# A change to a kernel

A Trainium2 kernel in Tile. Each change is traced through the code before it is run; then its result is given, and at the end why.

## The inputs

From the reference program:

~~~python
D_MODEL = 1024
BATCH = 1
SEQ = 2048
DEPTH = 1
HEAD_DIM = 64
BRANCH_WIDTH = D_MODEL // 2
DIFF_HEADS = BRANCH_WIDTH // (2 * HEAD_DIM)
DIFF_VDIM = 2 * HEAD_DIM
FOX_HEADS = BRANCH_WIDTH // HEAD_DIM
DIL_HEADS = BRANCH_WIDTH // HEAD_DIM
DIL_PATTERNS = ((128, 1), (512, 4), (2048, 16))
N_BRANCHES = 3
Q_BLOCK = 128
RMS_EPS = 1e-6
ALIBI_MAX_EXP = 8.0
kernel_name = "hybrid_diff_fox_dilated_gated_block"
_SPLITS = (
    ("diff_q", 2 * DIFF_HEADS * HEAD_DIM), ("diff_k", 2 * DIFF_HEADS * HEAD_DIM),
    ("diff_v", DIFF_HEADS * DIFF_VDIM), ("diff_z", BRANCH_WIDTH),
    ("fox_q", FOX_HEADS * HEAD_DIM), ("fox_k", FOX_HEADS * HEAD_DIM),
    ("fox_v", FOX_HEADS * HEAD_DIM), ("fox_f", FOX_HEADS), ("fox_z", BRANCH_WIDTH),
    ("dil_q", DIL_HEADS * HEAD_DIM), ("dil_k", DIL_HEADS * HEAD_DIM),
    ("dil_v", DIL_HEADS * HEAD_DIM), ("dil_z", BRANCH_WIDTH),
    ("merge_g", N_BRANCHES * D_MODEL),
)
_NAMES = [n for n, _ in _SPLITS]
def setup_inputs(seed: int = 0) -> dict:
    key = jax.random.key(seed)
    ks = jax.random.split(key, 10)
    f32 = jnp.float32
    x = jax.random.normal(ks[0], (BATCH, SEQ, D_MODEL), f32)
    norm_g = 1.0 + 0.05 * jax.random.normal(ks[1], (DEPTH, D_MODEL), f32)
    w_in = jax.random.normal(ks[2], (DEPTH, D_MODEL, IN_WIDTH), f32) * D_MODEL ** -0.5
    fox_fb = jax.random.uniform(ks[3], (DEPTH, FOX_HEADS), f32, minval=1.0, maxval=4.0)
    diff_lam = 0.1 * jax.random.normal(ks[4], (DEPTH, 4, HEAD_DIM), f32)
    diff_norm_g = 1.0 + 0.05 * jax.random.normal(ks[5], (DEPTH, DIFF_HEADS * DIFF_VDIM), f32)
    w_branch = jax.random.normal(ks[6], (DEPTH, N_BRANCHES, BRANCH_WIDTH, D_MODEL), f32) * BRANCH_WIDTH ** -0.5
    w_out = jax.random.normal(ks[7], (DEPTH, D_MODEL, D_MODEL), f32) * D_MODEL ** -0.5
    final_g = 1.0 + 0.05 * jax.random.normal(ks[8], (D_MODEL,), f32)
    return {"x": x, "norm_g": norm_g, "w_in": w_in, "fox_fb": fox_fb, "diff_lam": diff_lam,
            "diff_norm_g": diff_norm_g, "w_branch": w_branch, "w_out": w_out, "final_g": final_g}
def setup_inputs(seed=0):
    import zlib
    import numpy as np
    out = dict(_drawn_inputs(seed))
    spreads = {}
    factors = {'diff_lam': 29.441, 'diff_norm_g': 4.491}
    for name, (base, spread) in spreads.items():
        noise = np.random.default_rng([zlib.crc32(name.encode()), seed]).standard_normal(out[name].shape)
        drawn = base * np.exp(spread * noise) if base else spread * noise
        out[name] = __import__('jax').numpy.asarray(drawn.astype(out[name].dtype))
    for name, factor in factors.items():
        out[name] = (out[name] * factor).astype(out[name].dtype)
    return out
~~~

## The kernel

This version passes the check below. Parts that the changes do not touch are left out, as marked.

~~~python
import math
from contextlib import ExitStack
import concourse.bass as bass
import concourse.tile as tile
from concourse import mybir
from concourse.masks import make_identity
from concourse._compat import with_exitstack
F16 = mybir.dt.float16
BF16 = mybir.dt.bfloat16
F32 = mybir.dt.float32
I32 = mybir.dt.int32
AF = mybir.ActivationFunctionType
ALU = mybir.AluOpType
AX = mybir.AxisListType
PSUM = bass.MemoryType.PSUM
DRAM = bass.MemoryType.DRAM
P = 128
S = 2048
NB = S // P
D = 1024
KC = D // P
HD = 64
EXPMASK = 0x7F800000
LAM_INIT = 0.8 - 0.6 * math.exp(0.0)
EPS = 1e-6
QSH = 2.0 ** -22
NEG = -1e36
DILS = (1, 4, 16)
OFF_DQ, OFF_DK, OFF_DV, OFF_DZ = 0, 512, 1024, 1536
OFF_FQ, OFF_FK, OFF_FV, OFF_FF, OFF_FZ = 2048, 2560, 3072, 3584, 3592
OFF_LQ, OFF_LK, OFF_LV, OFF_LZ = 4104, 4616, 5128, 5640
OFF_G = 6152
E_SLOTS = 6
V_SLOTS = 5
LAG = 2
ET_SLOTS = 4
def slices(start, step, n):
    return slice(start, start + step * (n - 1) + 1, step)
def run_all(gen):
    for _ in gen:
        pass
class Filler:
    def __init__(self):
        self.queue = []
        self.credit = 0.0
    def add(self, gen):
        self.queue.append(gen)
    def step(self):
        while self.queue:
            try:
                c = next(self.queue[0])
            except StopIteration:
                self.queue.pop(0)
                continue
            return c
        return None
    def pump(self, ns):
        self.credit += ns
        while self.credit > 0:
            c = self.step()
            if c is None or c < 0:
                self.credit = 0.0
                return
            self.credit -= c
    def drain(self):
        while self.queue:
            c = self.step()
            assert c is None or c >= 0
        self.credit = 0.0
@with_exitstack
# ... lines 71 to 83 left out
):
    nc = tc.nc
    V, A, G, T, Q = nc.vector, nc.scalar, nc.gpsimd, nc.tensor, nc.sync
# ... lines 87 to 89 left out
    cp = ctx.enter_context(tc.tile_pool(name="cp", bufs=1))
    st = ctx.enter_context(tc.tile_pool(name="st", bufs=4))
    dr = ctx.enter_context(tc.tile_pool(name="dr", bufs=1, space=DRAM))
    ps_tr = ctx.enter_context(tc.tile_pool(name="ps_tr", bufs=1, space=PSUM))
    ps_dn = ctx.enter_context(tc.tile_pool(name="ps_dn", bufs=2, space=PSUM))
    ident = cp.tile([P, P], F32, name="ident")
    make_identity(nc, ident)
    uTd = [dr.tile([P, 2, S], F16, name=f"uTd{i}") for i in range(12)]
    su = cp.tile([P, 12], F32, name="su")
    def pow2_floor(dst, src):
        V.tensor_single_scalar(dst.bitcast(I32), src.bitcast(I32), EXPMASK, op=ALU.bitwise_and)
    def pow2_over(dst, E, k):
        V.tensor_scalar(dst, E, 2.0 ** -k, None, op0=ALU.mult)
        V.reciprocal(dst, dst)
        V.tensor_scalar(dst, dst, 1.5, None, op0=ALU.mult)
        pow2_floor(dst, dst)
    def global_pow2(col, name):
        pb = ps_tr.tile([P, 512], F32, tag="tr", name=f"pb_{name}")
        T.transpose(pb[:, :P], col.to_broadcast([P, P]), ident)
        E = st.tile([P, 1], F32, tag="gp", name=f"E_{name}")
        V.tensor_reduce(E, pb[:, :P], axis=AX.X, op=ALU.max)
        V.tensor_scalar(E, E, 1e-30, None, op0=ALU.max)
        pow2_floor(E, E)
        return E
    def rsqrt_refined(dst, ms, name, w):
        s = st.tile([P, 16], F32, tag="rq1", name=f"rs_{name}", bufs=2)[:, :w]
        t = st.tile([P, 16], F32, tag="rq2", name=f"rt_{name}", bufs=2)[:, :w]
        A.activation(s, ms, AF.Sqrt)
        V.reciprocal(dst, s)
        V.tensor_scalar(t, ms, 3e38, None, op0=ALU.min)
        V.tensor_mul(t, t, dst)
        V.tensor_mul(t, t, dst)
        V.tensor_scalar(t, t, -0.5, 1.5, op0=ALU.mult, op1=ALU.add)
        V.tensor_mul(dst, dst, t)
    sgx = ExitStack()
    xpool = sgx.enter_context(tc.tile_pool(name="xpool", bufs=1))
    xT = [[xpool.tile([P, KC, 512], F16, tag=f"xT{i}_{tg}", name=f"xT{i}_{tg}") for tg in range(4)] for i in range(2)]
    mn = ExitStack()
    big = mn.enter_context(tc.tile_pool(name="big", bufs=1))
    ps_sc = mn.enter_context(tc.tile_pool(name="ps_sc", bufs=3, space=PSUM))
    ps_po = mn.enter_context(tc.tile_pool(name="ps_po", bufs=2, space=PSUM))
    def e_tile(name, shape=(P, 1024), dt=F32):
        return big.tile(list(shape), dt, tag="e", name=name, bufs=E_SLOTS)
    def bl_tile(name):
        return big.tile([P, 256], F32, tag="bl", name=name, bufs=2)
    def q2_tile(name, dt=F16):
        return big.tile([P, 512], dt, tag="q2", name=name, bufs=4)
    def bias_tile(name, shape=(P, S), dt=F32):
        return big.tile(list(shape), dt, tag="bias", name=name, bufs=2)
    def t_tile(name):
        return big.tile([P, 8, P], F16, tag="eT", name=name, bufs=ET_SLOTS)
    def split_tile(name):
        return big.tile([P, 2, 512], F16, tag="eT", name=name, bufs=ET_SLOTS)
    def v_tile(name, shape):
        return big.tile(list(shape), F16, tag="v", name=name, bufs=V_SLOTS)
    def sg_tile(name):
        return big.tile([P, 512], F32, tag="eT", name=name, bufs=ET_SLOTS)
    def yz_tile(name):
        return big.tile([P, NB, P], F32, tag="yz", name=name, bufs=3)
    def o_tile(name):
        return big.tile([P, 132], F32, tag="otmp", name=name, bufs=4)[:, :P]
    def tr_bank(name):
        return ps_tr.tile([P, 512], F32, tag="tr", name=name)
    def dn_bank(name):
        return ps_dn.tile([P, 512], F32, tag="dn", name=name)
    def sc_bank(name):
        return ps_sc.tile([P, 512], F32, tag="sc", name=name)
    def po_bank(name):
        return ps_po.tile([P, 512], F32, tag="po", name=name)
    def st1(tag, name, w=1, bufs=4):
        return st.tile([P, w], F32, tag=tag, name=name, bufs=bufs)
    gx = cp.tile([P, KC], F32, name="gx")
    ixs = cp.tile([P, 1], F32, name="ixs")
    g8 = e_tile("g8")[:KC, :P]
    Q.dma_start(g8, norm_g.rearrange("o (k p) -> (o k) p", p=P))
    pb = ps_tr.tile([P, 512], F32, tag="tr", name="pb_g")
    T.transpose(pb[:, :KC], g8, ident[:KC, :KC])
    V.tensor_copy(gx, pb[:, :KC])
    gm = st.tile([P, 1], F32, tag="gm", name="gm")
    V.tensor_reduce(gm, gx, axis=AX.X, op=ALU.max, apply_absolute_value=True)
    Eg = global_pow2(gm, "g")
    isg = st.tile([P, 1], F32, tag="gm", name="isg")
    pow2_over(isg, Eg, 9)
    V.tensor_scalar(gx, gx, isg, None, op0=ALU.mult)
    V.tensor_scalar(ixs, Eg, 2.0 ** -9, None, op0=ALU.mult)
    def abs_max(t, name):
        part = st1("am4", f"amp_{name}", 4, 2)
        am = st1("gm", f"am_{name}")
        f = t.rearrange("p k c -> p (k c)")
        for i in range(4):
            V.tensor_reduce(part[:, i:i + 1], f[:, 512 * i:512 * i + 512], axis=AX.X, op=ALU.max, apply_absolute_value=True)
            yield 1000
        V.tensor_reduce(am, part, axis=AX.X, op=ALU.max)
        return am
    def prep(pieces, name):
        stg = big.tile([P, KC, 256], F32, tag="stg", name=f"stg_{name}", bufs=1)
# ... lines 186 to 191 left out
        E = global_pow2(am, name)
        sw = st1("sw", f"sw_{name}", 1, 2)
        pow2_over(sw, E, 13)
        wt = big.tile([P, 2, KC, 256], F16, tag="w", name=f"w_{name}", bufs=2)
# ... lines 196 to 206 left out
    def mm_steps(dst, pairs, ns, per):
        n = len(pairs)
        for i, (l, r) in enumerate(pairs):
            T.matmul(dst, l, r, start=(i == 0), stop=(i == n - 1))
            if (i + 1) % per == 0 or i == n - 1:
                yield ns * per
    def mm_all(dst, pairs):
        n = len(pairs)
        for i, (l, r) in enumerate(pairs):
            T.matmul(dst, l, r, start=(i == 0), stop=(i == n - 1))
    def proj_unit(gr, j, tgs=range(4)):
        name = f"{gr['n']}_{j}"
        wt = gr["wqk"]
        if gr["stk"][j] is None:
            gr["stk"][j] = big.tile([P, 2, S], F16, tag="stk", name=f"stk_{name}", bufs=3)
        stack = gr["stk"][j]
        for tg in tgs:
# ... lines 224 to 235 left out
    def new_group(g):
        br, i = divmod(g, 4)
        return {"n": f"g{g}", "br": br, "i": i, "stk": [None, None], "g": g, "vdone": 0, "v": [None] * 4}
    def prep_qk(gr):
        br, i = gr["br"], gr["i"]
# ... lines 241 to 245 left out
        b = cp.tile([P, 4], F32, tag="cst", name=f"c_{gr['n']}", bufs=3)
# ... lines 247 to 251 left out
    def prep_vz(gr):
        br, i = gr["br"], gr["i"]
        v0, z0 = ((OFF_DV, OFF_DZ), (OFF_FV, OFF_FZ), (OFF_LV, OFF_LZ))[br]
        gr["wvz"], zs = yield from prep([(v0 + P * i, P), (z0 + P * i, P)], gr["n"] + "vz")
        b = cp.tile([P, 3], F32, tag="cv", name=f"cv_{gr['n']}", bufs=3)
        V.tensor_scalar(b[:, 0:1], zs, 2.0 ** 22, None, op0=ALU.mult)
        pow2_over(b[:, 1:2], zs, -8)
        V.tensor_copy(b[:, 2:3], zs)
        gr["dv"], gr["idv"], gr["zs"] = b[:, 0:1], b[:, 1:2], b[:, 2:3]
    def tok_proj(pd, wt, off, t4):
        for b in range(4):
            prs = []
            for k in range(KC):
                wh = wt[:, 0, k, off:off + P]
                wl = wt[:, 1, k, off:off + P]
                xh = xT[0][t4][:, k, P * b:P * b + P]
                xl = xT[1][t4][:, k, P * b:P * b + P]
                prs += [(xh, wh), (xh, wl), (xl, wh)]
            yield from mm_steps(pd[:, P * b:P * b + P], prs, 56, 24)
    def fill_v(gr, tgs=range(4)):
        if gr["br"] == 2 and "vd" not in gr:
            gr["vd"] = dr.tile([S, 2 * P], F16, tag="vd", name=f"vd_{gr['n']}", bufs=2)
# ... lines 274 to 284 left out
    def fill_z(gr):
        z = yz_tile(f"z_{gr['n']}")
        gr["z"] = z
        for t4 in range(4):
            pd = dn_bank(f"pz_{gr['n']}_{t4}")
            yield from tok_proj(pd, gr["wvz"], P, t4)
            A.activation(z[:, 4 * t4:4 * t4 + 4].rearrange("p b c -> p (b c)"), pd, AF.Copy, scale=gr["zs"])
    nlam = cp.tile([P, 1], F32, name="nlam")
    lamA = cp.tile([P, 1], F32, name="lamA")
    iA = cp.tile([P, 1], F32, name="iA")
    def setup_lam():
        dl = e_tile("dl")[:, :256].rearrange("p (a c) -> p a c", a=4)
        Q.dma_start(dl, diff_lam.to_broadcast([P, 4, HD]))
        pr = e_tile("dlp")[:, :128].rearrange("p (a c) -> p a c", a=2)
        for a in range(2):
            V.tensor_mul(pr[:, a], dl[:, 2 * a], dl[:, 2 * a + 1])
        s = st1("lam", "lam_s", 2, 1)
        V.tensor_reduce(s, pr, axis=AX.X, op=ALU.add)
# ... lines 303 to 305 left out
        V.tensor_scalar(lam, lam, LAM_INIT, None, op0=ALU.add)
# ... lines 307 to 310 left out
        pow2_floor(ab, ab)
        pow2_over(lamA, ab, -11)
        V.tensor_scalar(iA, ab, 2.0 ** 11, None, op0=ALU.mult)
    def x_phase(tg):
        xb = []
        ms = st1("xms", f"xms{tg}", 4, 2)
        for b in range(4):
            t = e_tile(f"xb{tg}_{b}")
            r = (4 * tg + b) * P
            Q.dma_start(t, x2[r:r + P])
            junk = bias_tile(f"xj{tg}_{b}")
            A.activation(junk[:, :D], t, AF.Square, accum_out=ms[:, b:b + 1])
            xb.append(t)
        rs = st1("xrs", f"xrs{tg}", 4, 2)
        V.tensor_scalar(ms, ms, 1.0 / D, EPS, op0=ALU.mult, op1=ALU.add)
        rsqrt_refined(rs, ms, f"x{tg}", 4)
        for b in range(4):
            V.tensor_scalar(xb[b], xb[b], rs[:, b:b + 1], None, op0=ALU.mult)
        for k in range(KC):
            pt = tr_bank(f"px{tg}_{k}")
            for b in range(4):
                T.transpose(pt[:, P * b:P * b + P], xb[b][:, P * k:P * k + P], ident)
            hi = xT[0][tg][:, k]
            A.activation(hi, pt, AF.Copy, scale=gx[:, k:k + 1])
            V.scalar_tensor_tensor(xT[1][tg][:, k], pt, gx[:, k:k + 1], hi, op0=ALU.mult, op1=ALU.subtract)
    def scores(gr, u, q2s, qsl, ps, ksl):
        stk = gr["stk"][u]
        T.matmul(ps, stk[:, 0, qsl], stk[:, 1, ksl], start=True, stop=False)
        T.matmul(ps, q2s, stk[:, 1, ksl], start=False, stop=True)
    def make_q2(gr, u, i):
        stk = gr["stk"][u]
        t = q2_tile(f"q2_{gr['n']}_{u}_{i}")
        ts = slice(512 * i, 512 * i + 512)
        Q.dma_start(t[0:64], stk[64:128, 0, ts])
        Q.dma_start(t[64:128], stk[0:64, 0, ts])
        return t
    def softmax_rows(gr, u, q2, qb, bias_of, diag, den_of, name):
        n = qb + 1
        nk = n * P
        nch = (n + 3) // 4
        qsl = slice(P * qb, P * qb + P)
        off = P * (qb % 4)
        pm = st1("pm", f"pm_{name}", 5)
        np_ = 0
        et = [e_tile(f"e_{name}_{i}") for i in range((nk + 1023) // 1024)]
        for ch in range(nch):
            w = min(512, nk - 512 * ch)
            ps = sc_bank(f"s_{name}_{ch}")
            scores(gr, u, q2[:, off:off + P], qsl, ps[:, :w], slice(512 * ch, 512 * ch + w))
            o = 512 * (ch % 2)
            segs = [(0, w, bias_of(512 * ch, w))]
            if diag is not None and ch == nch - 1:
                segs = [(w - P, P, diag)]
                if w > P:
                    segs.append((0, w - P, bias_of(512 * ch, w - P)))
            for a, sw, b in segs:
                V.tensor_tensor_reduce(out=et[ch // 2][:, o + a:o + a + sw], in0=ps[:, a:a + sw], in1=b, scale=1.0, scalar=-3e38,
                                       op0=ALU.add, op1=ALU.max, accum_out=pm[:, np_:np_ + 1])
                np_ += 1
            yield
        nm = st1("nm", f"nm_{name}")
        if np_ > 1:
            V.tensor_reduce(nm, pm[:, :np_], axis=AX.X, op=ALU.max)
            V.tensor_mul(nm, nm, gr["nc"])
        else:
            V.tensor_mul(nm, pm[:, 0:1], gr["nc"])
        for i, e in enumerate(et):
            w = min(1024, nk - 1024 * i)
            A.activation(e[:, :w], e[:, :w], AF.Exp, bias=nm, scale=gr["c"], accum_out=den_of(i))
        return et
    def pv_mm(po, eh, el, lh, hh, first, last):
        T.matmul(po, eh, lh, start=first, stop=False)
        T.matmul(po, eh, hh, start=False, stop=False)
        T.matmul(po, el, hh, start=False, stop=last)
    def to_halves(ets, n, scale, name):
        hs = []
        for i, e in enumerate(ets):
            w = min(1024, n * P - 1024 * i)
            h = e_tile(f"h_{name}_{i}", (P, 2048), F16)
            for o in range(0, w, 512):
                cw = min(512, w - o)
                hi = h[:, 2 * o:2 * o + cw]
                A.activation(hi, e[:, o:o + cw], AF.Copy, scale=scale)
                V.scalar_tensor_tensor(h[:, 2 * o + cw:2 * o + 2 * cw], e[:, o:o + cw], scale, hi, op0=ALU.mult, op1=ALU.subtract)
            hs.append(h)
        return hs
    def transposed_pv(hs, n, dd, vsel, name, fin):
        nch = (n + 3) // 4
        box = {}
        def pv(ch, eh):
            if ch == 0:
                box["po"] = po_bank(f"po_{name}")
            po = box["po"][:, :dd]
            nb = min(4, n - 4 * ch)
            for b in range(nb):
                kb = 4 * ch + b
                lh, hh = vsel(kb)
                pv_mm(po, eh[:, b], eh[:, nb + b], lh, hh, kb == 0, kb == n - 1)
            if ch == nch - 1:
                fin(po)
        for ch in range(nch):
            w = min(4, n - 4 * ch) * P
            eh = t_tile(f"eT_{name}_{ch}")
            o = 1024 * (ch % 2)
            Q.dma_start_transpose(eh[:, 0:2 * w // P], hs[ch // 2][:, o:o + 2 * w])
            pvq.append(lambda ch=ch, eh=eh: pv(ch, eh))
            yield
    def prologue_diff(gr):
        h = gr["i"]
        bias = bias_tile(f"bias_{gr['n']}")
        gr["bias"] = bias
        G.iota(bias, pattern=[[1, S]], base=-(S - P), channel_multiplier=-1, allow_small_or_imprecise_dtypes=True)
        bs = st1("gm", f"bs_{gr['n']}")
        V.tensor_scalar(bs, gr["ic"], 2.0 ** (-2 * (h + 1)), None, op0=ALU.mult)
        A.activation(bias, bias, AF.Copy, scale=bs)
        G.affine_select(out=bias[:, S - P:], in_=bias[:, S - P:], pattern=[[-1, P]], compare_op=ALU.is_ge, fill=NEG, base=0, channel_multiplier=1)
        yield 100
    def jobs_diff(gr):
        bias = gr["bias"]
        rO = cp.tile([P, NB, 2], F32, tag="rO", name=f"rO_{gr['n']}", bufs=2)
        y = yz_tile(f"y_{gr['n']}")
        ssq = cp.tile([P, NB], F32, tag="ssq", name=f"ssq_{gr['n']}", bufs=2)
        gr["y"], gr["ssq"], gr["rO"] = y, ssq, rO
        q2 = [None, None]
        def job(qb):
            n = qb + 1
            nk = n * P
            name = f"{gr['n']}_{qb}"
            hold = {}
            def S_():
                if qb % 4 == 0:
                    for u in range(2):
                        q2[u] = make_q2(gr, u, qb // 4)
                es = []
                ne = (n + 7) // 8
                den = st.tile([P, 2, 2], F32, tag="den", name=f"den_{name}")
                for u in range(2):
                    et = yield from softmax_rows(
                        gr, u, q2[u], qb, lambda a, w: bias[:, S - P - P * qb + a:S - P - P * qb + a + w], None,
                        lambda i: den[:, i, u:u + 1], f"{gr['n']}_{u}_{qb}")
                    es.append(et)
                a = st1("aa", f"a_{name}")
                if ne > 1:
                    V.tensor_add(den[:, 0], den[:, 0], den[:, 1])
                V.reciprocal(rO[:, qb], den[:, 0])
                V.tensor_mul(a, den[:, 0, 0:1], nlam)
                V.tensor_mul(a, a, rO[:, qb, 1:2])
                for i in range(len(es[0])):
                    w = min(1024, nk - 1024 * i)
                    V.scalar_tensor_tensor(es[0][i][:, :w], es[1][i][:, :w], a, es[0][i][:, :w], op0=ALU.mult, op1=ALU.add)
                hold["e"] = to_halves(es[0], n, lamA, name)
            def T_():
                def fin(po):
                    A.activation(y[:, qb], po, AF.Copy)
                    A.activation(o_tile(f"ot_{name}"), y[:, qb], AF.Square, accum_out=ssq[:, qb:qb + 1])
                yield from transposed_pv(hold["e"], n, P, lambda kb: (gr["v"][kb // 4][:, kb % 4, 0:P], gr["v"][kb // 4][:, kb % 4, P:2 * P]), name, fin)
            ne = (n + 7) // 8
            nch = (n + 3) // 4
            return {"S": S_, "T": T_, "eS": 2 * ne, "eT": ne, "nS": 2 * nch, "nT": nch, "v": n, "cost": n * (2 * 2 * 56 + 109 + 165)}
        return [job(qb) for qb in range(NB)]
    def post_diff(gr):
        y, z = gr["y"], gr["z"]
# ... lines 473 to 490 left out
    cs = cp.tile([P, NB, 8], F32, name="cs")
    def fill_f():
        ft = e_tile("ft")
        stg = ft[:, 0:64].rearrange("p (k c) -> p k c", c=8)
# ... lines 495 to 499 left out
        V.tensor_reduce(am, stg, axis=AX.XY, op=ALU.max, apply_absolute_value=True)
        yield 1000
        E = global_pow2(am, "f")
# ... lines 503 to 511 left out
        for tb in range(NB):
# ... lines 513 to 528 left out
        A.activation(w, w, AF.Exp, scale=-1.0)
        V.tensor_scalar(z, w, 2.0, None, op0=ALU.add)
# ... lines 531 to 538 left out
        V.tensor_scalar(f, f, 0.0, None, op0=ALU.min)
# ... lines 540 to 556 left out
    def build_R(gr, u):
        h = 2 * gr["i"] + u
        if u == 0:
            nic = cp.tile([P, 1], F32, tag="nic", name=f"nic_{gr['n']}", bufs=2)
# ... lines 561 to 563 left out
        R = bias_tile(f"R_{gr['n']}_{u}")
        gr["R"][u] = R
        for c4 in range(4):
            pt = tr_bank(f"pR_{gr['n']}_{u}_{c4}")
            for b in range(4):
                T.transpose(pt[:, P * b:P * b + P], cs[:, 4 * c4 + b, h:h + 1].to_broadcast([P, P]), ident)
            A.activation(R[:, 512 * c4:512 * c4 + 512], pt, AF.Copy, scale=gr["nic"])
            yield 436
    def prologue_fox(gr):
        yield from build_R(gr, 0)
    def jobs_fox(gr):
        y = yz_tile(f"y_{gr['n']}")
        dn = cp.tile([P, NB, 2, 2], F32, tag="gst", name=f"dn_{gr['n']}", bufs=2)
        gr["y"], gr["dn"] = y, dn
        G.memset(dn, 0.0)
        q2 = [None, None]
        def job(u, qb):
            n = qb + 1
            name = f"{gr['n']}_{u}_{qb}"
            hold = {}
            def S_():
                if u == 1 and qb == 0:
                    yield from build_R(gr, 1)
                R = gr["R"][u]
                if qb % 4 == 0:
                    q2[u] = make_q2(gr, u, qb // 4)
                bl = bl_tile(f"bl_{name}")[:, :P]
                G.affine_select(out=bl, in_=R[:, P * qb:P * qb + P], pattern=[[-1, P]], compare_op=ALU.is_ge, fill=NEG,
                                base=0, channel_multiplier=1)
                es = yield from softmax_rows(
                    gr, u, q2[u], qb, lambda a, w: R[:, a:a + w], bl,
                    lambda i: dn[:, qb, u, i:i + 1], name)
                hold["e"] = to_halves(es, n, 2.0 ** 14, name)
            def T_():
                def vsel(kb):
                    vb = gr["v"][kb // 4][:, kb % 4]
                    return vb[:, HD * u:HD * u + HD], vb[:, P + HD * u:P + HD * u + HD]
                def fin(po):
                    A.activation(y[:, qb, HD * u:HD * u + HD], po, AF.Copy)
                yield from transposed_pv(hold["e"], n, HD, vsel, name, fin)
            ne = (n + 7) // 8
            nch = (n + 3) // 4
            return {"S": S_, "T": T_, "eS": ne, "eT": ne, "nS": nch + (4 if u == 1 and qb == 0 else 0), "nT": nch, "v": n,
                    "cost": n * (2 * 56 + 109 + 86)}
        return [job(u, qb) for u in range(2) for qb in range(NB)]
    def post_fox(gr):
        y, dn = gr["y"], gr["dn"]
        r = st1("pf", f"pf_{gr['n']}", 2 * NB, 2)
        V.tensor_reduce(r, dn.rearrange("p b u e -> p (b u) e"), axis=AX.X, op=ALU.add)
        V.reciprocal(r, r)
        yv = y.rearrange("p b (u c) -> p (b u) c", u=2)
        for i in range(4):
            sl = slice(8 * i, 8 * i + 8)
            G.tensor_tensor(yv[:, sl], yv[:, sl], r[:, sl].unsqueeze(2).to_broadcast([P, 8, HD]), op=ALU.mult)
            yield 1200
    def prologue_dil(gr):
        i = gr["i"]
        q2 = []
        for u in range(2):
            t = e_tile(f"q2_{gr['n']}_{u}", (P, S), F16)
            Q.dma_start(t[0:64], gr["stk"][u][64:128, 0])
            Q.dma_start(t[64:128], gr["stk"][u][0:64, 0])
            q2.append(t)
        gr["q2"] = q2
        bt = {}
# ... lines 629 to 641 left out
    def load_v_dil(gr):
        gr["vp"] = [None, None, None]
        for p in (1, 2):
            d = DILS[p]
            vt = bias_tile(f"v{p}_{gr['n']}", (P, NB, 2 * P), F16)
            Q.dma_start(vt.rearrange("p (r j) c -> p r j c", r=d), gr["vd"].rearrange("(j i r) c -> i r j c", i=P, r=d))
            gr["vp"][p] = vt
        yield 100
    def jobs_dil(gr):
        y = yz_tile(f"y_{gr['n']}")
        s1 = cp.tile([P, NB, 4], F32, tag="gst", name=f"s1_{gr['n']}", bufs=2)
        gr["y"], gr["s1"] = y, s1
        od = [None] + [dr.tile([S, 132], F32, tag=f"od{p}", name=f"od{p}_{gr['n']}", bufs=2) for p in (1, 2)]
        gr["od"] = od
        bt, q2 = gr["bt"], gr["q2"]
        def job(p, b0):
# ... lines 658 to 660 left out
            name = f"{gr['n']}_{p}_{b0}"
            kn = 1 if j == 0 else 2
            w = P * kn
            q0 = d * P * j + r_
            k0 = q0 - d * P * (kn - 1)
            hold = {}
            def S_():
                ps = sc_bank(f"s_{name}")
                e = e_tile(f"e_{name}")
                if p == 0:
                    dst, sm = y[:, b0], s1[:, b0]
                else:
                    ro = big.tile([P, 132], F32, tag="otmp", name=f"ro_{name}", bufs=4)
                    dst, sm = ro[:, :P], ro[:, P:]
                    hold["ro"] = ro
                hold["dst"] = dst
                nm = st1("nm2", f"nm_{name}", 2)
                for u in range(2):
                    scores(gr, u, q2[u][:, slices(q0, d, P)], slices(q0, d, P), ps[:, 256 * u:256 * u + w], slices(k0, d, w))
                for u in range(2):
                    V.tensor_tensor_reduce(out=e[:, 256 * u:256 * u + w], in0=ps[:, 256 * u:256 * u + w], in1=bt[p, u][:, 256 - w:256],
                                           scale=1.0, scalar=-3e38, op0=ALU.add, op1=ALU.max, accum_out=sm[:, u:u + 1])
                V.tensor_mul(nm, sm[:, 0:2], gr["nc"].to_broadcast([P, 2]))
                for u in range(2):
                    A.activation(e[:, 256 * u:256 * u + w], e[:, 256 * u:256 * u + w], AF.Exp, bias=nm[:, u:u + 1], scale=gr["c"],
                                 accum_out=sm[:, 2 + u:3 + u])
                if w < 256:
                    e3 = e[:, :512].rearrange("p (u c) -> p u c", u=2)[:, :, :w]
                else:
                    e3 = e[:, :512]
                hv = e[:, 512:].bitcast(F16)
                hi, lo = hv[:, 0:2 * w], hv[:, 2 * w:4 * w]
                if w < 256:
                    hi, lo = (t.rearrange("p (u c) -> p u c", u=2) for t in (hi, lo))
                A.activation(hi, e3, AF.Copy, scale=2.0 ** 14)
                V.scalar_tensor_tensor(lo, e3, 2.0 ** 14, hi, op0=ALU.mult, op1=ALU.subtract)
                hold["h"] = hv[:, 0:4 * w]
                yield
            def T_():
                eh = t_tile(f"eT_{name}")
                Q.dma_start_transpose(eh[:, 0:4 * kn], hold["h"])
                def pv():
                    po = po_bank(f"po_{name}")
                    for u in range(2):
                        for b in range(kn):
                            vb = r_ * nj + j - (kn - 1) + b
                            vv = gr["v"][vb // 4][:, vb % 4] if p == 0 else gr["vp"][p][:, vb]
                            pv_mm(po[:, HD * u:HD * u + HD], eh[:, kn * u + b], eh[:, kn * (2 + u) + b],
                                  vv[:, HD * u:HD * u + HD], vv[:, P + HD * u:P + HD * u + HD], b == 0, b == kn - 1)
                    A.activation(hold["dst"], po[:, :P], AF.Copy)
                    if p > 0:
                        Q.dma_start(od[p].rearrange("(j i r) c -> r j i c", i=P, r=d)[r_, j], hold["ro"])
                pvq.append(pv)
                yield
            return {"S": S_, "T": T_, "eS": 1, "eT": 1, "nS": 1, "nT": 1, "v": b0 + 1 if p == 0 else NB, "cost": 2 * kn * (2 * 56 + 109 + 86)}
        return [job(p, b0) for p in range(3) for b0 in range(NB)]
    def post_dil(gr):
# ... lines 718 to 723 left out
        mx = st.tile([P, NB, 2], F32, tag="mx", name=f"mx_{n}", bufs=1)
        w = st.tile([P, 3, NB, 2], F32, tag="wc", name=f"wc_{n}", bufs=1)
# ... lines 726 to 730 left out
        A.activation(w, w, AF.Exp, scale=gr["c"])
# ... lines 732 to 750 left out
    def post(gr):
# ... lines 752 to 766 left out
        E = global_pow2(am, "u" + n)
# ... lines 768 to 770 left out
        if gr["br"] == 0:
            V.tensor_copy(sg_, s)
        else:
            V.tensor_mul(sg_, s, gr["idv"])
        yield 1500
        for t4 in range(4):
# ... lines 777 to 779 left out
            ut = split_tile(f"uT_{n}_{t4}")
            A.activation(ut[:, 0], pt, AF.Copy, scale=s)
            V.scalar_tensor_tensor(ut[:, 1], pt, s, ut[:, 0], op0=ALU.mult, op1=ALU.subtract)
            Q.dma_start(uTd[gr["g"]][:, :, 512 * t4:512 * t4 + 512], ut)
            yield 1000
    groups = [new_group(g) for g in range(12)]
    prologues = (prologue_diff, prologue_fox, prologue_dil)
    jobmakers = (jobs_diff, jobs_fox, jobs_dil)
    fl = Filler()
    def gate(gr):
        while not gr.get("Sdone"):
            yield -1
    pvq = []
    def drive(gr, cap, limit, total_fill):
        jobs = jobmakers[gr["br"]](gr)
        wts = [jb["cost"] + 1500 for jb in jobs]
        tw = sum(wts)
        nxt = 0
        for i, jb in enumerate(jobs):
            gens = []
            while nxt < len(jobs):
                held = sum(jobs[k]["eT"] for k in range(i, nxt))
                if nxt > i and (nxt - i > limit or held + jobs[nxt]["eS"] > cap):
                    break
                gens.append(nxt)
                if nxt == i:
                    for _ in jobs[nxt]["S"]():
                        fl.pump(300)
                    gens.pop()
                nxt += 1
            sN = sum(jobs[k]["nS"] for k in gens)
            tN = jb["nT"]
            while gr["vdone"] < jb["v"]:
                c = fl.step()
                assert c is not None and c >= 0, (gr["n"], i)
            def schain():
                for k in gens:
                    yield from jobs[k]["S"]()
            def tstep():
                if next(tg_, 0) is None:
                    while len(pvq) > LAG:
                        pvq.pop(0)()
                    return True
                return False
            ev = [(0.55 * k / max(sN, 1), 0) for k in range(sN)] + [(0.1 + 0.9 * k / tN, 1) for k in range(tN)]
            ev.sort()
            sg, tg_ = schain(), jb["T"]()
            share = total_fill * wts[i] / tw
            prev = 0.0
            for pos, kind in ev + [(1.0, 2)]:
                fl.pump(share * (pos - prev))
                prev = pos
                if kind == 0:
                    next(sg, None)
                elif kind == 1:
                    tstep()
            run_all(sg)
            while tstep():
                pass
            if nxt == len(jobs):
                gr["Sdone"] = True
        while pvq:
            pvq.pop(0)()
    def tail_step(gen):
        for _ in gen:
            yield 1500
    acc = [None] * KC
# ... lines 847 to 849 left out
    Dall = cp.tile([P, 3 * KC], F32, name="Dall")
    sm = cp.tile([P, KC], F32, name="sm")
# ... lines 852 to 854 left out
    def make_acc(fb):
        tag, bufs = (("stk", 3), ("bias", 2), ("yz", 3))[0 if fb < 3 else 1 if fb < 5 else 2]
        t = big.tile([P, S], F32, tag=tag, name=f"acc{fb}", bufs=bufs)
        acc[fb] = t
        accv[fb] = t.bitcast(F16).rearrange("p (t two) -> p t two", two=2)
    def make_rat(br):
        smin = st1("smin", f"smin{br}", 1, 2)
        V.tensor_reduce(smin, su[:, 4 * br:4 * br + 4], axis=AX.X, op=ALU.min)
        rat = st1("rat", f"rat{br}", 5, 3)
        pow2_over(rat[:, 0:4], su[:, 4 * br:4 * br + 4], 0)
        V.tensor_scalar(rat[:, 0:4], rat[:, 0:4], smin, None, op0=ALU.mult)
        pow2_over(rat[:, 4:5], smin, 0)
        rats[br] = rat
    def load_u(br, tg):
        ts = slice(512 * tg, 512 * tg + 512)
        if tg < 3:
            for h in range(2):
                t = e_tile(f"u{br}_{tg}_{h}", (P, 2, 2, 512), F16)
                for k in range(2):
                    Q.dma_start(t[:, k], uTd[4 * br + 2 * h + k][:, :, ts])
                    us[br, tg, 2 * h + k] = t[:, k]
        else:
            for k in range(4):
                t = v_tile(f"u{br}_{tg}_{k}", (P, 2, 512))
                Q.dma_start(t, uTd[4 * br + k][:, :, ts])
                us[br, tg, k] = t
    def tail_load(i):
        br, fb = seq[i]
        stg = big.tile([P, 12, P], F32, tag="stg", name=f"sg_{br}_{fb}", bufs=1)
        c0 = OFF_G + D * br + P * fb
        Q.dma_start(stg[:, 0:8], w2[:, c0:c0 + P].rearrange("(k p) c -> p k c", p=P))
        Q.dma_start(stg[:, 8:12], w_branch[0, br, :, P * fb:P * fb + P].rearrange("(k p) c -> p k c", p=P))
        loaded[i] = stg
    def tail_conv(i):
        br, fb = seq[i]
        if rats[br] is None:
            make_rat(br)
        stg = loaded.pop(i)
        name = f"{br}_{fb}"
        am = st1("am2", f"am_{name}", 5, 2)
        sf = stg.rearrange("p k c -> p (k c)")
        for h in range(3):
            V.tensor_reduce(am[:, h:h + 1], sf[:, 512 * h:512 * h + 512], axis=AX.X, op=ALU.max, apply_absolute_value=True)
        V.tensor_max(am[:, 0:1], am[:, 0:1], am[:, 1:2])
        yield
# ... lines 900 to 913 left out
        wt = big.tile([P, 2, 12, P], F16, tag="w", name=f"wt_{name}", bufs=2)
# ... lines 915 to 924 left out
    def gate_mm(i, tg):
        br, fb = seq[i]
        wt = conv[i][0]
        pg = dn_bank(f"pg_{br}_{fb}_{tg}")
        prs = []
        for k in range(KC):
            prs += [(wt[:, 0, k], xT[0][tg][:, k]), (wt[:, 0, k], xT[1][tg][:, k]), (wt[:, 1, k], xT[0][tg][:, k])]
        yield from mm_steps(pg, prs, 216, 6)
        return pg
    def gate_raw(i):
        br, fb = seq[i]
        make_acc(fb)
        for tg in range(4):
            pg = yield from gate_mm(i, tg)
            A.activation(acc[fb][:, 512 * tg:512 * tg + 512], pg, AF.Copy, scale=conv[i][1])
    def gate_sig(i, tg):
        br, fb = seq[i]
# ... lines 942 to 951 left out
        sg = acc[fb][:, ts] if br == 0 else sg_tile(f"sgm_{br}_{fb}_{tg}")
        A.activation(sg, pg, AF.Sigmoid, scale=conv[i][1])
        return sg
    def branch(i, tg, sg):
        br, fb = seq[i]
        wt, gds, bds = conv[i]
# ... lines 958 to 964 left out
        V.scalar_tensor_tensor(sg, pb_, bds, sg, op0=ALU.mult, op1=ALU.mult)
# ... lines 966 to 971 left out
    orat = cp.tile([P, KC + 2], F32, name="orat")
    ods = cp.tile([P, 4], F32, name="ods")
    wo = [None] * 4
    def out_prep(c):
        if c == 0:
            V.tensor_reduce(orat[:, KC + 1:], sm, axis=AX.X, op=ALU.min)
            pow2_over(orat[:, 0:KC], sm, 0)
            V.tensor_scalar(orat[:, 0:KC], orat[:, 0:KC], orat[:, KC + 1:], None, op0=ALU.mult)
            pow2_over(orat[:, KC:KC + 1], orat[:, KC + 1:], 0)
        stg = xpool.tile([P, KC, 256], F32, tag=f"xT1_{c}", name=f"so_{c}")
        Q.dma_start(stg, w_out[0, :, 256 * c:256 * c + 256].rearrange("(k p) c -> p k c", p=P))
        am = st1("gm", f"amo_{c}")
        V.tensor_reduce(am, stg, axis=AX.XY, op=ALU.max, apply_absolute_value=True)
        E = global_pow2(am, f"o{c}")
        so = st1("so", f"sco_{c}", KC + 1, 2)
# ... lines 987 to 989 left out
        wt = xpool.tile([P, 2, KC, 256], F16, tag=f"xT0_{c}", name=f"wo_{c}")
        for k in range(KC):
            A.activation(wt[:, 0, k], stg[:, k], AF.Copy, scale=so[:, k:k + 1])
            V.scalar_tensor_tensor(wt[:, 1, k], stg[:, k], so[:, k:k + 1], wt[:, 0, k], op0=ALU.mult, op1=ALU.subtract)
        wo[c] = wt
    xo = {}
    def out_mm(tb, c):
        ts = slice(P * tb, P * tb + P)
        if tb not in xo:
            xo[tb] = (e_tile(f"xr{tb}"), e_tile(f"oo{tb}"))
            Q.dma_start(xo[tb][0], x2[ts])
        pd = (po_bank, sc_bank, dn_bank)[(4 * tb + c) % 3](f"pout_{tb}_{c}")
        prs = []
        for k in range(KC):
            prs += [(accv[k][:, ts, 0], wo[c][:, 0, k]), (accv[k][:, ts, 0], wo[c][:, 1, k]), (accv[k][:, ts, 1], wo[c][:, 0, k])]
        mm_all(pd[:, :256], prs)
        xs = xo[tb][0][:, 256 * c:256 * c + 256]
        V.scalar_tensor_tensor(xs, pd[:, :256], ods[:, c:c + 1], xs, op0=ALU.mult, op1=ALU.add)
    def out_fin(tb):
        xr, oo = xo[tb]
        ms = st1("fms", f"fms{tb}", 2, 2)
        A.activation(oo, xr, AF.Square, accum_out=ms[:, 0:1])
        V.tensor_scalar(ms[:, 0:1], ms[:, 0:1], 1.0 / D, EPS, op0=ALU.mult, op1=ALU.add)
        rsqrt_refined(ms[:, 1:2], ms[:, 0:1], f"f{tb}", 1)
        for h in range(2):
            sl = slice(512 * h, 512 * h + 512)
            V.scalar_tensor_tensor(oo[:, sl], xr[:, sl], ms[:, 1:2], fg[h], op0=ALU.mult, op1=ALU.mult)
        Q.dma_start(out2[P * tb:P * tb + P], oo)
    setup_lam()
    g0 = groups[0]
    x_phase(0)
    run_all(prep_qk(g0))
    x_phase(1)
    for tg in range(4):
        for j in range(2):
            run_all(proj_unit(g0, j, [tg]))
        if tg == 0:
            run_all(prep_vz(g0))
# ... lines 1028 to 1031 left out
        gr = groups[g]
# ... lines 1033 to 1061 left out
        fl.credit = 0.0
        drive(gr, E_SLOTS - (2 if gr["br"] == 2 else 0), 3, total)
        fl.drain()
    for tg in range(4):
# ... lines 1066 to 1070 left out
    for tg in range(4):
# ... lines 1072 to 1074 left out
    for tg in range(4):
# ... lines 1076 to 1079 left out
    for tg in range(4):
# ... lines 1081 to 1084 left out
        br, fb = seq[i]
        cv = tail_conv(i + 1) if i + 1 < n else iter(())
        for tg in range(4):
# ... lines 1088 to 1107 left out
        for tb in range(3):
            out_mm(tb, c)
    for tb in range(3):
        out_fin(tb)
    for tb in range(3, NB):
# ... lines 1113 to 1117 left out
_INS = ["x", "norm_g", "w_in", "fox_fb", "diff_lam", "diff_norm_g", "w_branch", "w_out", "final_g"]
_OUTS = [((1, 2048, 1024), "float32")]
def kernel(**inputs):
# ... lines 1121 to 1127 left out
    for name in _INS:
        a = _np.ascontiguousarray(inputs[name])
        arrays[f"in_{name}_dram"] = a
        args.append(nc.dram_tensor(f"in_{name}_dram", a.shape, _mybir.dt.from_np(a.dtype), kind="ExternalInput").ap())
    for i, (shape, dtype) in enumerate(_OUTS):
        dt = _mybir.dt.from_np(_np.dtype(dtype))
        args.append(nc.dram_tensor(f"out_{i}_dram", shape, dt, kind="ExternalOutput").ap())
# ... lines 1135 to 1139 left out
~~~

## The check

Each version is built for the chip and then run in the instruction-level simulator with its race detector on. The run must end, and the outputs must be finite and agree with the reference within bounds. A version can fail by a data race, a semaphore race, a deadlock, NaN or inf, wrong values, a read of memory that it has not written, or a refusal by the build. The simulator fills memory that was never written with NaN and refuses most reads of bytes that still belong to an earlier tile. Tile gives a tile its slot at its first write; tiles of one tag take their slots in the order in which the code first writes them, while other ready work may be reordered; a deadlock over slots is found when the kernel is built.

## Change 1, to the kernel above

~~~diff
--- before.py
+++ after.py
@@ -30,15 +30,17 @@
 OFF_FQ, OFF_FK, OFF_FV, OFF_FF, OFF_FZ = 2048, 2560, 3072, 3584, 3592
 OFF_LQ, OFF_LK, OFF_LV, OFF_LZ = 4104, 4616, 5128, 5640
 OFF_G = 6152
-E_SLOTS = 6
+E_SLOTS = 5
 V_SLOTS = 5
-LAG = 2
+LAG = 3
+SFRAC = 0.4
 ET_SLOTS = 4
 def slices(start, step, n):
     return slice(start, start + step * (n - 1) + 1, step)
 def run_all(gen):
     for _ in gen:
         pass
+END = object()
 class Filler:
     def __init__(self):
         self.queue = []
@@ -136,6 +138,9 @@
         return big.tile([P, 512], dt, tag="q2", name=name, bufs=4)
     def bias_tile(name, shape=(P, S), dt=F32):
         return big.tile(list(shape), dt, tag="bias", name=name, bufs=2)
+    live = [0]
+    def h_tile(name):
+        return big.tile([P, 1024], F16, tag="h", name=name, bufs=2)
     def t_tile(name):
         return big.tile([P, 8, P], F16, tag="eT", name=name, bufs=ET_SLOTS)
     def split_tile(name):
@@ -315,7 +320,13 @@
         xb = []
         ms = st1("xms", f"xms{tg}", 4, 2)
         for b in range(4):
-            t = e_tile(f"xb{tg}_{b}")
+            if tg % 2 == 0:
+                t = e_tile(f"xb{tg}_{b}")
+            elif b % 2 == 0:
+                pair = yz_tile(f"xb{tg}_{b}").rearrange("p (a b) c -> p a (b c)", a=2)
+                t = pair[:, 0]
+            else:
+                t = pair[:, 1]
             r = (4 * tg + b) * P
             Q.dma_start(t, x2[r:r + P])
             junk = bias_tile(f"xj{tg}_{b}")
@@ -352,9 +363,12 @@
         off = P * (qb % 4)
         pm = st1("pm", f"pm_{name}", 5)
         np_ = 0
-        et = [e_tile(f"e_{name}_{i}") for i in range((nk + 1023) // 1024)]
+        et = []
         for ch in range(nch):
             w = min(512, nk - 512 * ch)
+            if ch % 2 == 0:
+                et.append(e_tile(f"e_{name}_{ch // 2}"))
+                live[0] += 1
             ps = sc_bank(f"s_{name}_{ch}")
             scores(gr, u, q2[:, off:off + P], qsl, ps[:, :w], slice(512 * ch, 512 * ch + w))
             o = 512 * (ch % 2)
@@ -382,19 +396,7 @@
         T.matmul(po, eh, lh, start=first, stop=False)
         T.matmul(po, eh, hh, start=False, stop=False)
         T.matmul(po, el, hh, start=False, stop=last)
-    def to_halves(ets, n, scale, name):
-        hs = []
-        for i, e in enumerate(ets):
-            w = min(1024, n * P - 1024 * i)
-            h = e_tile(f"h_{name}_{i}", (P, 2048), F16)
-            for o in range(0, w, 512):
-                cw = min(512, w - o)
-                hi = h[:, 2 * o:2 * o + cw]
-                A.activation(hi, e[:, o:o + cw], AF.Copy, scale=scale)
-                V.scalar_tensor_tensor(h[:, 2 * o + cw:2 * o + 2 * cw], e[:, o:o + cw], scale, hi, op0=ALU.mult, op1=ALU.subtract)
-            hs.append(h)
-        return hs
-    def transposed_pv(hs, n, dd, vsel, name, fin):
+    def transposed_pv(et, n, dd, vsel, scale, name, fin):
         nch = (n + 3) // 4
         box = {}
         def pv(ch, eh):
@@ -410,9 +412,14 @@
                 fin(po)
         for ch in range(nch):
             w = min(4, n - 4 * ch) * P
+            e = et[ch // 2][:, 512 * (ch % 2):512 * (ch % 2) + w]
+            h = h_tile(f"h_{name}_{ch}")
+            A.activation(h[:, :w], e, AF.Copy, scale=scale)
+            V.scalar_tensor_tensor(h[:, w:2 * w], e, scale, h[:, :w], op0=ALU.mult, op1=ALU.subtract)
+            if ch % 2 == 1 or ch == nch - 1:
+                live[0] -= 1
             eh = t_tile(f"eT_{name}_{ch}")
-            o = 1024 * (ch % 2)
-            Q.dma_start_transpose(eh[:, 0:2 * w // P], hs[ch // 2][:, o:o + 2 * w])
+            Q.dma_start_transpose(eh[:, 0:2 * w // P], h[:, :2 * w])
             pvq.append(lambda ch=ch, eh=eh: pv(ch, eh))
             yield
     def prologue_diff(gr):
@@ -458,12 +465,13 @@
                 for i in range(len(es[0])):
                     w = min(1024, nk - 1024 * i)
                     V.scalar_tensor_tensor(es[0][i][:, :w], es[1][i][:, :w], a, es[0][i][:, :w], op0=ALU.mult, op1=ALU.add)
-                hold["e"] = to_halves(es[0], n, lamA, name)
+                live[0] -= ne
+                hold["e"] = es[0]
             def T_():
                 def fin(po):
                     A.activation(y[:, qb], po, AF.Copy)
                     A.activation(o_tile(f"ot_{name}"), y[:, qb], AF.Square, accum_out=ssq[:, qb:qb + 1])
-                yield from transposed_pv(hold["e"], n, P, lambda kb: (gr["v"][kb // 4][:, kb % 4, 0:P], gr["v"][kb // 4][:, kb % 4, P:2 * P]), name, fin)
+                yield from transposed_pv(hold["e"], n, P, lambda kb: (gr["v"][kb // 4][:, kb % 4, 0:P], gr["v"][kb // 4][:, kb % 4, P:2 * P]), lamA, name, fin)
             ne = (n + 7) // 8
             nch = (n + 3) // 4
             return {"S": S_, "T": T_, "eS": 2 * ne, "eT": ne, "nS": 2 * nch, "nT": nch, "v": n, "cost": n * (2 * 2 * 56 + 109 + 165)}
@@ -590,17 +598,16 @@
                 bl = bl_tile(f"bl_{name}")[:, :P]
                 G.affine_select(out=bl, in_=R[:, P * qb:P * qb + P], pattern=[[-1, P]], compare_op=ALU.is_ge, fill=NEG,
                                 base=0, channel_multiplier=1)
-                es = yield from softmax_rows(
+                hold["e"] = yield from softmax_rows(
                     gr, u, q2[u], qb, lambda a, w: R[:, a:a + w], bl,
                     lambda i: dn[:, qb, u, i:i + 1], name)
-                hold["e"] = to_halves(es, n, 2.0 ** 14, name)
             def T_():
                 def vsel(kb):
                     vb = gr["v"][kb // 4][:, kb % 4]
                     return vb[:, HD * u:HD * u + HD], vb[:, P + HD * u:P + HD * u + HD]
                 def fin(po):
                     A.activation(y[:, qb, HD * u:HD * u + HD], po, AF.Copy)
-                yield from transposed_pv(hold["e"], n, HD, vsel, name, fin)
+                yield from transposed_pv(hold["e"], n, HD, vsel, 2.0 ** 14, name, fin)
             ne = (n + 7) // 8
             nch = (n + 3) // 4
             return {"S": S_, "T": T_, "eS": ne, "eT": ne, "nS": nch + (4 if u == 1 and qb == 0 else 0), "nT": nch, "v": n,
@@ -667,6 +674,7 @@
             def S_():
                 ps = sc_bank(f"s_{name}")
                 e = e_tile(f"e_{name}")
+                live[0] += 1
                 if p == 0:
                     dst, sm = y[:, b0], s1[:, b0]
                 else:
@@ -699,6 +707,7 @@
             def T_():
                 eh = t_tile(f"eT_{name}")
                 Q.dma_start_transpose(eh[:, 0:4 * kn], hold["h"])
+                live[0] -= 1
                 def pv():
                     po = po_bank(f"po_{name}")
                     for u in range(2):
@@ -792,52 +801,33 @@
     pvq = []
     def drive(gr, cap, limit, total_fill):
         jobs = jobmakers[gr["br"]](gr)
+        n = len(jobs)
         wts = [jb["cost"] + 1500 for jb in jobs]
         tw = sum(wts)
-        nxt = 0
+        sj = 0
+        sgen = jobs[0]["S"]()
         for i, jb in enumerate(jobs):
-            gens = []
-            while nxt < len(jobs):
-                held = sum(jobs[k]["eT"] for k in range(i, nxt))
-                if nxt > i and (nxt - i > limit or held + jobs[nxt]["eS"] > cap):
+            share = total_fill * wts[i] / tw
+            tgen = jb["T"]()
+            while True:
+                while sj < n and (sj <= i or sj - i <= limit) and live[0] < cap:
+                    if next(sgen, END) is not END:
+                        fl.pump(SFRAC * total_fill * wts[sj] / tw / jobs[sj]["nS"])
+                    else:
+                        sj += 1
+                        if sj < n:
+                            sgen = jobs[sj]["S"]()
+                        else:
+                            gr["Sdone"] = True
+                assert sj > i
+                while gr["vdone"] < jb["v"]:
+                    c = fl.step()
+                    assert c is not None and c >= 0, (gr["n"], i)
+                if next(tgen, END) is END:
                     break
-                gens.append(nxt)
-                if nxt == i:
-                    for _ in jobs[nxt]["S"]():
-                        fl.pump(300)
-                    gens.pop()
-                nxt += 1
-            sN = sum(jobs[k]["nS"] for k in gens)
-            tN = jb["nT"]
-            while gr["vdone"] < jb["v"]:
-                c = fl.step()
-                assert c is not None and c >= 0, (gr["n"], i)
-            def schain():
-                for k in gens:
-                    yield from jobs[k]["S"]()
-            def tstep():
-                if next(tg_, 0) is None:
-                    while len(pvq) > LAG:
-                        pvq.pop(0)()
-                    return True
-                return False
-            ev = [(0.55 * k / max(sN, 1), 0) for k in range(sN)] + [(0.1 + 0.9 * k / tN, 1) for k in range(tN)]
-            ev.sort()
-            sg, tg_ = schain(), jb["T"]()
-            share = total_fill * wts[i] / tw
-            prev = 0.0
-            for pos, kind in ev + [(1.0, 2)]:
-                fl.pump(share * (pos - prev))
-                prev = pos
-                if kind == 0:
-                    next(sg, None)
-                elif kind == 1:
-                    tstep()
-            run_all(sg)
-            while tstep():
-                pass
-            if nxt == len(jobs):
-                gr["Sdone"] = True
+                while len(pvq) > LAG:
+                    pvq.pop(0)()
+                fl.pump((1 - SFRAC) * share / jb["nT"])
         while pvq:
             pvq.pop(0)()
     def tail_step(gen):
~~~

### Trace

1. The diff, hunk by hunk.
- Constants: `E_SLOTS` 6 to 5, `LAG` 2 to 3, new `SFRAC` and `END`.
- `live` counter; new tag "h", two slots of [P, 1024] F16.
- `x_phase`: odd `tg` stages x in halves of "yz" tiles.
- `softmax_rows`: "e" tiles are appended per pair of chunks, counted in `live`.
- `to_halves` is removed; `transposed_pv` makes each chunk's halves in "h".
- `jobs_diff`, `jobs_fox`, `jobs_dil`: scale argument, `live` bookkeeping.
- `drive`: S steps run while `live[0] < cap`, between T steps.

2. Space. One "e" slot is 1024 × 4 = 4096 bytes per partition. Two "h" slots are 2 × 1024 × 2 = 4096 bytes. The sum is unchanged.

3. `x_phase`. A "yz" tile is [P, 16, 128] F32; `"p (a b) c -> p a (b c)"` with a=2 gives [P, 2, 1024], so `pair[:, 0]` is [P, 1024], the shape of `x2[r:r + P]`. `pair` is set at b=0 and b=2 and read at b=1 and b=3. The DMA writes each half before the `Square` and the scaling read it. Odd phases need two of three "yz" slots, even phases four "e" tiles of five. Both fit.

4. Halves. For n=6: chunk 0 has w=512, chunk 1 w=256. `h[:, :w]` takes hi from ScalarE and `h[:, w:2 * w]` the remainder from VectorE, both SBUF to SBUF. The transpose reads `h[:, :2 * w]`, all written, into `eh[:, 0:2 * w // P]`: eight blocks, then four. The matmuls read `eh[:, b]` and `eh[:, nb + b]` with nb=4, then nb=2. The diff merge into `es[0]` precedes T, and `lamA` reaches T as `scale`. The values are as before.

5. Does LAG=3 overrun "eT"? Before a T step `pvq` holds at most three entries; the step adds the fourth tile, and the loop pops to three before the next. Four slots suffice. A `split_tile` written by the filler is a fourth beside three pending, and its readers are emitted in the same step. This closes on `while len(pvq) > LAG`.

6. Can `drive` stall on `live`? Diff qb=15: each u takes two "e" tiles, at most four for the job alone. With job i holding two, job i+1 takes three and stops at live=5; T of job i lowers the count, so S can resume. When `sj == i`, only that job is counted, at most 4 < 5, so it completes, and `live[0] -= ne` leaves 2. `assert sj > i` holds. For dilated jobs the cap is 3 with one tile each, plus two resident q2 tiles: five. In every case the older tiles' release depends on their T steps (the conversions, or for dilated jobs the transpose), which need "eT" and "po" slots, and for diff and fox jobs "h" slots, that turn over in order.

7. Are there "e" holders not counted by `live`? `ft` of `fill_f` is one (its body is partly left out). One partial diff job of four plus `ft` is five, and older jobs' tiles drain through T. `prologue_dil` adds two q2 tiles, possibly while the fox group's last tiles are live; those drain independently too. In `jobs_dil`, `ro` in "otmp" (four slots) can be written ahead of pending `pv` calls, but an earlier `pv` depends on nothing in a later S, so the scheduler can run it first. No cycle appears in the main loop.

8. The other users of tag "e" lie in the tail, which the diff does not edit but whose slot count it lowers. In `load_u`, `if tg < 3: for h in range(2): t = e_tile(f"u{br}_{tg}_{h}", (P, 2, 2, 512), F16)`. For one branch the tiles are (0,0), (0,1), (1,0), (1,1), (2,0), (2,1): six. With `tg == 3` four "v" tiles are taken, within `V_SLOTS = 5`. Six was exactly the old `E_SLOTS`; it is now five.

9. Must all six live together? They are stored under `us[br, tg, k]`, keyed without `fb`. The tail works by units `br, fb = seq[i]`, each with `for tg in range(4)` inside, and `branch(i, tg, sg)` for a unit needs that branch's u at each tg. There are KC=8 values of fb: `acc = [None] * KC`, and `make_acc` runs per fb. So u(br, tg=0) is read by the first unit and again by the units up to the eighth, and its slot is free only after that last read.

10. Trip by hand, first branch. Tiles 1 to 5 take the five slots. Tile 6, u(br, 2, 1), has its first write in a DMA that needs a slot. Unit fb=0 handles tg=0 and tg=1, whose data are in slots; at tg=2, k=2 and k=3 come from tile 6. Could the scheduler run the tg=0 work of the remaining units first, so that tile 1 is released? Each unit's weights are `tag="w"` with `bufs=2`. The third unit's weights cannot be written until the first or the second unit's tile is released, which needs that unit's tg=2 matmuls, which need tile 6. The eighth unit's tg=0 read of tile 1 therefore comes after tile 6, while tile 6 waits for a slot that only such last reads free. That is a cycle independent of timing.

11. Could it be escaped? A reload of u for each unit would break the lifetime, but the calls are in omitted lines, unchanged by the diff; the tile names carry branch, tg and half but no fb, and a second load per unit would be a second tile of the same name. Using another br order does not help, since a branch alone needs six. `live` plays no part here, since the tail does not use it.

12. `out_mm`: `xr` for three tbs are written first, and `oo` only in `out_fin`, one after another. Three plus `oo` fit in five slots, so this is a minor place.

13. Weighing. The halves, the "h" ring, the "yz" staging and the new drive loop close on their own lines. `load_u` needs six "e" tiles resident for a branch while `E_SLOTS = 5`, and the two-slot "w" tag prevents reordering around it. The exact call lines of the tail are unseen, which leaves a small doubt. The forecast is a slot deadlock, reported when the kernel is built.

Verdict before the run: it deadlocks (chance of passing: 6 in 100).

### Result

The version deadlocked.

~~~text
DeadlockException: Deadlock detected!
Tile so_0_40103 (needed by I-40104, InstDMACopy from kernel.py::972) is waiting for a slot of tag 'xT1_0' of pool 'xpool' (bufs=1); all of that tag's slots are held by xT1_0_94.
Tile so_1_40181 (needed by I-40182, InstDMACopy from kernel.py::972) is waiting for a slot of tag 'xT1_1' of pool 'xpool' (bufs=1); all of that tag's slots are held by xT1_1_95.
Tile so_2_40259 (needed by I-40260, InstDMACopy from kernel.py::972) is waiting for a slot of tag 'xT1_2' of pool 'xpool' (bufs=1); all of that tag's slots are held by xT1_2_96.
Tile so_3_40337 (needed by I-40338, InstDMACopy from kernel.py::972) is waiting for a slot of tag 'xT1_3' of pool 'xpool' (bufs=1); all of that tag's slots are held by xT1_3_97.
Tile u1_3_1_36694 (needed by I-36695, InstDMACopy from kernel.py::869) is waiting for a slot of tag 'v' of pool 'big' (bufs=5); all of that tag's slots are held by u0_3_0_34948, u0_3_1_34950, u0_3_2_34952, u0_3_3_34954, u1_3_0_36692.
Tile u0_2_1_34945 (needed by I-34946, InstDMACopy from kernel.py::864) is waiting for a slot of tag 'e' of pool 'big' (bufs=5); all of that tag's slots are held by u0_0_0_34930, u0_0_1_34933, u0_1_0_34936, u0_1_1_34939, u0_2_0_34942.
Tile sg_0_3_35305 (needed by I-35306, InstDMACopy from kernel.py::875) is waiting for a slot of tag 'stg' of pool 'big' (bufs=1); all of that tag's slots are held by sg_0_2_35182.
Tile wt_0_2_35292 (needed by I-35293, InstActivation from kernel.py::908) is waiting for a slot of tag 'w' of pool 'big' (bufs=2); all of that tag's slots are held by wt_0_0_34052, wt_0_1_34989.
Tile pbr_0_1_3_35370 (needed by I-35371, InstMatmult from kernel.py::221) is waiting for a slot of tag 'po' of pool 'ps_po' (bufs=2); all of that tag's slots are held by pbr_0_0_2_35231, pbr_0_1_2_35343.
If the tiles on a line above must be live at the same time, raise bufs= for their tag or give some of them another tag.
  line 1125, in kernel: with _tile.TileContext(nc) as tc:
~~~

## Trying a fix

Steps 8 to 10 found it: u0_2_1_34945 is the sixth tile, waiting at tag 'e' (bufs=5), and wt_0_2 waits at 'w' (bufs=2). A repair can house those 4096 bytes elsewhere; the two 2048-byte "h" slots, unused in the tail, supply them without enlarging the pool.

~~~diff
--- before.py
+++ after.py
@@ -859,9 +859,14 @@
         ts = slice(512 * tg, 512 * tg + 512)
         if tg < 3:
-            for h in range(2):
+            for h in range(1 if tg == 2 else 2):
                 t = e_tile(f"u{br}_{tg}_{h}", (P, 2, 2, 512), F16)
                 for k in range(2):
                     Q.dma_start(t[:, k], uTd[4 * br + 2 * h + k][:, :, ts])
                     us[br, tg, 2 * h + k] = t[:, k]
+            if tg == 2:
+                for k in (2, 3):
+                    t = h_tile(f"u{br}_{tg}_{k}").rearrange("p (a c) -> p a c", a=2)
+                    Q.dma_start(t, uTd[4 * br + k][:, :, ts])
+                    us[br, tg, k] = t
         else:
             for k in range(4):
~~~

One branch now holds five "e", two "h" and four "v" tiles, each within its count, and the pool size is unchanged. Each "h" view is [P, 2, 512], like the "v" tiles. The next branch's "h" loads wait only for this branch's last reads. Left-out tail lines may hold another "e" tile, and the new main loop's values have not yet been checked, since the build stopped first. A pass is likely. Chance of passing: 86 in 100.

The patched version passed the check.

The run confirms that five "e" tiles, two "h" tiles and four "v" tiles carry a branch, and that no further fault shows in this check; the patched version was not run on a chip. The patch cures the fault. It keeps `E_SLOTS = 5` and gives up no part of the change. By the same count the half of another `tg` below 3 could move to "h" instead; that was not run. The forecast's "may hold another "e" tile" was a guess at left-out lines.

## Why change 1 failed

The rule comes from the message: tiles that must be live together need as many slots, or another tag. The entries in `us` carry no `fb`, so one load serves all units of a branch. Before change 1 `E_SLOTS` equalled what `load_u` takes in that tag; nothing else protected these lines.

On a chip. The build stops while the instructions are being ordered, so no program exists and nothing reaches a chip.

The trace in hindsight. Steps 8 to 10 decided it, and they hold on the shortage and on the two "w" slots that prevent reordering. Step 8 opens too widely in saying that the other users of tag "e" lie in the tail: `g8`, `dl` and `dlp` are "e" tiles of the setup code, and no step counts them; the message names none of them. Step 11 left the reload per unit open because the call lines are omitted; the message speaks against it, since `u0_0_0` is still held while a `pbr_0_1_3` tile already waits. Steps 7 and 12 rest partly on left-out lines (the body of `fill_f`, the later `out_mm` loop). The patched version passed with `xr` and `oo` still in "e", so step 12's count held in that run.

To carry over. When a shared slot count is lowered for a rewritten loop, recount every other user of that tag, including untouched functions such as `load_u`. Sum the tiles whose last reader comes after the next tile's first write, and check whether another small tag blocks reordering around it.
